# A change to a kernel

A Trainium2 kernel in raw Bass. Each change is traced through the code before it is run; then its result is given, and at the end why.

## The inputs

From the reference program:

~~~python
D_MODEL = 1024
BATCH = 1
SEQ = 512
DEPTH = 1
MEM_LEN = 256
SSM_WIDTH = 512
SSM_GROUP = 16
SSM_GROUPS = SSM_WIDTH // SSM_GROUP
SSM_STATE = 64
SSM_DT_MIN = 1e-3
SSM_DT_MAX = 1e-1
SSM_EIG_CLIP = -1e-4
N_HEADS = 16
N_KV_HEADS = 4
HEAD_DIM = 64
GQA_GROUP = N_HEADS // N_KV_HEADS
CMP_BLOCK = 32
CMP_STRIDE = 16
CMP_HIDDEN = 256
SLC_BLOCK = 64
SLC_TOP_N = 8
WINDOW = 512
Q_BLOCK = 64
SEL_BIG = 1e9
X_HEADS = 4
X_HEAD_DIM = D_MODEL // X_HEADS
D_FF = 256 * ((8 * D_MODEL + 3 * 256 - 1) // (3 * 256))
DEEPNORM_ALPHA = (2.0 * DEPTH) ** 0.25
DEEPNORM_BETA = (8.0 * DEPTH) ** -0.25
LN_EPS = 1e-5
Q_WIDTH = N_HEADS * HEAD_DIM
KV_WIDTH = 2 * N_KV_HEADS * HEAD_DIM
IN_SPLITS = (SSM_WIDTH, Q_WIDTH, KV_WIDTH, KV_WIDTH, KV_WIDTH, 3 * N_HEADS, 2 * D_MODEL)
IN_WIDTH = sum(IN_SPLITS)
kernel_name = "hybrid_s5_nsa_deepnorm_layer"
~~~

The reference program's inputs, by name, type and shape:

~~~text
x: float32 [1, 512, 1024]
mem: float32 [1, 256, 1024]
ln_emb_g: float32 [1024]
ln_emb_b: float32 [1024]
w_in: float32 [1, 1024, 5168]
ssm_a_re: float32 [1, 32, 64]
ssm_a_im: float32 [1, 32, 64]
ssm_b_re: float32 [1, 32, 64, 16]
ssm_b_im: float32 [1, 32, 64, 16]
ssm_c_re: float32 [1, 32, 16, 64]
ssm_c_im: float32 [1, 32, 16, 64]
ssm_d: float32 [1, 512]
ssm_log_dt: float32 [1, 32]
ssm_w_glu: float32 [1, 512, 512]
ssm_b_glu: float32 [1, 512]
ssm_w_out: float32 [1, 512, 1024]
cmp_pos: float32 [1, 2, 32, 64]
cmp_w1: float32 [1, 2, 2048, 256]
cmp_b1: float32 [1, 2, 256]
cmp_w2: float32 [1, 2, 256, 64]
nsa_w_out: float32 [1, 1024, 1024]
w_out: float32 [1, 1024, 1024]
ln1_g: float32 [1, 1024]
ln1_b: float32 [1, 1024]
xattn_w_q: float32 [1, 1024, 1024]
xattn_w_kv: float32 [1, 1024, 2048]
xattn_w_o: float32 [1, 1024, 1024]
ln2_g: float32 [1, 1024]
ln2_b: float32 [1, 1024]
ffn_w_in: float32 [1, 1024, 5632]
ffn_w_out: float32 [1, 2816, 1024]
ln3_g: float32 [1, 1024]
ln3_b: float32 [1, 1024]
~~~

## The kernel

This version passes the check below. Parts that the changes do not touch are left out, as marked.

~~~python
import math
from contextlib import ExitStack
import concourse.bass as bass
from concourse import mybir
ALU = mybir.AluOpType
ACT = mybir.ActivationFunctionType
AX = mybir.AxisListType
F32 = mybir.dt.float32
F32R = mybir.dt.float32r
P = 128
D = 1024
T = 512
KT = D // P
MEM = 256
NG, GC, NS = 32, 16, 64
NGP = NG // 2
CH = 8
NCH = T // CH
NH, NKV, HD = 16, 4, 64
NCMP = 31
DFF = 2816
KF = DFF // P
XH = 4
ALPHA = 2.0 ** 0.25
EPS = 1e-5
MASKED = -1e30
MAX_FLOOR = -1e25
SLOPES = [2.0 ** (-8.0 * (h + 1) / NH) for h in range(NH)]
TWO_PI = 2 * math.pi
PI_A = 6.28125
PI_B = 0.0019340515136719
PI_C = TWO_PI - PI_A - PI_B
ROUND = 1.5 * 2.0 ** 23
C_U, C_Q, C_KVC, C_KVS, C_KVW, C_GN, C_GM = 0, 512, 1536, 2048, 2560, 3072, 3120
STAGES = [("u", 4), ("kvc", 4), ("q", 8), ("k", 4), ("gmixa", 4), ("glu", 2), ("gmixb", 4), ("sso", 4), ("v", 4),
          ("gmixc", 8), ("nsa", 8), ("wx", 16),
          ("xv", 8), ("xq", 8), ("xo", 8), ("fin", 2 * KF), ("fout", KF)]
BLOCKS = {}
UNITS = 4 * NH * 2
SCORE_BANKS = (0, 1, 6)
XSCORE_BANKS, XTURN = (2, 3, 0, 1), 3
DELTA_BANK = (0, 5)
TURN, PV = 8, 10
RING = 10
O_STEP = 11
TURN_BANKS = (2, 3, 7)
def unit(u):
    return 4 * (u // 16 % 2) + u % 16 // 4, u // 2 % 2, u % 2, 3 - u // 32
# ... lines 49 to 52 left out
NBLOCKS = _at
FOUR_FROM = BLOCKS["wx"] + 2
def build(nc, I, out):
    KB = 1024
    BASE = 16512
    RG = 72 * KB
    RX = 104 * KB
    RC = 202 * KB
    def at(name, shape, off, dt=F32):
        return nc.alloc_sbuf_tensor_at(name, shape, dt, offset=BASE + int(off))
# ... lines 63 to 66 left out
    hF = at("hF", [P, KT, T], 24 * KB)
    hHi = at("hHi", [P, KT, T], 40 * KB, F32R)
    hLo = at("hLo", [P, KT, T], 56 * KB, F32R)
    G = at("G", [P, 2 * KT, T], RX)
    ident = at("ident", [P, P], RC)
    mean_w = at("mean_w", [P, P], RC + 512)
    alpha_w = at("alpha_w", [P, P], RC + 512)
    vecT = at("vecT", [P, 72], RC + 1024)
    ET = at("ET", [P, 2, 8, NGP], RC + 1536)
    gates = at("gates", [P, 4, 3 * NH], RC + 3072)
# ... lines 77 to 84 left out
    sums = at("sums", [P, 2, 3, NH], c2 + 384)
# ... lines 86 to 101 left out
    LP = at("LP", [P, 2, 8, NGP], RG + 24 * KB)
    LD = at("LD", [P, 2, 8, NGP], RG + 25 * KB)
    FP = at("FP", [P, 2, 8, NGP], RG + 26 * KB)
# ... lines 105 to 114 left out
    H = at("H", [P, 2, NGP, NCH + 1], RX + 48 * KB)
    Ptmp = at("Ptmp", [P, NGP, CH, GC], RX + 48 * KB)
    UT = at("UT", [P, NG, NCH], RX + 57 * KB)
# ... lines 118 to 126 left out
    gLo = at("gLo", [P, 4, T], RX + 89 * KB, F32R)
    yF = at("yF", [P, 4, T], RX + 48 * KB)
    yHi = at("yHi", [P, 4, T], RX + 40 * KB, F32R)
    yLo = at("yLo", [P, 4, T], RX + 57 * KB, F32R)
    kqT = at("kqT", [P, 16, T], RG)
    qT, kvcT, kT = kqT[:, 0:8, :], kqT[:, 8:12, :], kqT[:, 12:16, :]
    gateT = G[0:3 * NH, 15, :]
    VA = at("VA", [P, 4, 512], RX + 32 * KB)
    Xc = at("Xc", [P, 2, NKV + 1, T], RX + 40 * KB)
    w1 = at("w1", [P, 2, 16, 256], RX + 65 * KB)
    w2 = at("w2", [P, 2, 2, 2 * HD], RX + 60 * KB)
    wg = at("wg", [P, KT, 3 * NH], RX + 62 * KB)
    hidK = at("hidK", [P, 2, NKV, 32], RX + 97 * KB)
    hidV = at("hidV", [P, 2, NKV, 4, 32], RX + 65 * KB)
    kS = at("kS", [P, 4, T], RG + 16 * KB)
    PTr = [at(f"PTr{i}", [P, T], RX + (40 + 2 * i) * KB) for i in range(4)]
    Tc = [at(f"Tc{i}", [P, NH, 32], RX + (52 + 2 * i) * KB) for i in range(2)]
    dist = at("dist", [P, T], RX + 56 * KB)
    Sr = [at(f"Sr{i}", [P, T], RX + (64 + 2 * i) * KB) for i in range(RING)]
# ... lines 146 to 155 left out
    sq = [at(f"sq{i}", [P, T], RX + (90 + 2 * i) * KB) for i in range(4)]
# ... lines 157 to 176 left out
    with ctx:
        def sem(name):
            return ctx.enter_context(nc.semaphore(name))
        bank = [ctx.enter_context(nc.psum_tensor(f"bank{i}", [P, 512], F32)) for i in range(8)]
        w_landed = [sem(f"w_landed{r}") for r in range(4)]
        w_hi_ready, w_lo_ready, w_used = sem("w_hi_ready"), sem("w_lo_ready"), sem("w_used")
# ... lines 183 to 208 left out
        v_ready, gate_done, gate_ready = sem("v_ready"), sem("gate_done"), sem("gate_ready")
        gate_sig, gate_turned = sem("gate_sig"), sem("gate_turned")
# ... lines 211 to 223 left out
        xc_ready, sq_ready, var_done, var_ready, sd_ready, nrm_ready, hf_ready = (
            sem("xc_ready"), sem("sq_ready"), sem("var_done"), sem("var_ready"),
            sem("sd_ready"), sem("nrm_ready"), sem("hf_ready"))
# ... lines 227 to 231 left out
        ssum_ready = sem("ssum_ready")
# ... lines 233 to 245 left out
        def rows(w):
            return w.rearrange("(k p) n -> p k n", p=P)
        TA = {"kvc": 2, "q": 6, "k": 14, "gmixa": 18, "gmixb": 22, "gmixc": 26}
        TA_END = 34
        TD = {"sso": 2, "nsa": 10, "wx": 18, "xq": 34, "xo": 42, "fout": 50}
        GM = {"gmixa": 0, "gmixb": 4, "gmixc": 8}
        def hi_of(c):
            return whi_late[c % 4] if c >= FOUR_FROM else whi[c % 2]
        def at_step(i, times, c):
            return c if i is None else i * times + c
        @block.sync
        def _(sp_):
            for a in range(4):
                sp_.dma_start(xtok[:, a, :], I["x"][0, a * P:(a + 1) * P, :]).then_inc(x_landed[a], 16)
            def load(c, i, dst, src):
                if i is not None or c >= 4:
                    sp_.wait_ge(w_used, at_step(i, 4, c - 3))
                for half in range(2):
                    sp_.dma_start(dst[half], src[half]).then_inc(w_landed[c % 4], 16)
            def by_k(c, src):
                nk = src.shape[1]
                dst = wraw[c % 4][:, :].rearrange("p (k n) -> p k n", k=nk)
                return [dst[:, 0:nk // 2], dst[:, nk // 2:nk]], [src[:, 0:nk // 2], src[:, nk // 2:nk]]
            def column_tile(c, i, w, c0):
                load(c, i, *by_k(c, rows(w)[:, :, bass.ds(c0, P)]))
            def row_tile(c, i, w, r0, c0):
                dst = [wraw[c % 4][:, 512 * e:512 * e + 512] for e in range(2)]
                load(c, i, dst, [w[bass.ds(r0, P), c0 + 512 * e:c0 + 512 * e + 512] for e in range(2)])
            def column_tiles(name, w, c0, tiles=None):
                b0 = BLOCKS[name]
                if tiles is None and dict(STAGES)[name] == 8:
                    with sp_.Fori(0, 2) as i:
                        for j in range(4):
                            column_tile(b0 + j, i, w, i * (4 * P) + (P * j + c0))
                else:
                    for t in tiles or range(dict(STAGES)[name]):
                        column_tile(b0 + t, None, w, P * t + c0)
            def row_tiles(name, w, c0):
                b0, count = BLOCKS[name], dict(STAGES)[name]
                with sp_.Fori(0, count // 4) as i:
                    for j in range(4):
                        row_tile(b0 + j, i, w, i * (4 * P) + P * j, c0)
                for t in range(count // 4 * 4, count):
                    row_tile(b0 + t, None, w, P * t, c0)
            def u_block(b):
                c = BLOCKS["u"] + b
                load(c, None, *by_k(c, rows(w_in)[:, 2 * b:2 * b + 2, C_U:C_U + 512]))
# ... lines 293 to 331 left out
            for z in range(2):
                for e in range(2):
# ... lines 334 to 336 left out
                    sp_.dma_start(dst[64:128, :, 0:T - 1], src[:, :, 1:T]).then_inc(xc_landed, 16)
            sp_.dma_start(wg[:, :, :], rows(w_in)[:, :, C_GN:C_GN + 3 * NH]).then_inc(wg_landed, 16)
            for e in range(2):
                for z in range(2):
# ... lines 341 to 366 left out
        def _(act):
# ... lines 368 to 376 left out
            def split(c, i=None):
                act.wait_ge(w_landed[c % 4], at_step(i, 32, c // 4 * 32 + 32))
                if i is not None or c >= 2:
                    act.wait_ge(w_used, at_step(i, 4, c - 3 if c >= FOUR_FROM + 2 else c - 1))
                act.activation(hi_of(c)[:, :], wraw[c % 4][:, :], ACT.Copy).then_inc(w_hi_ready, 1)
            def split_ahead(name):
                b0 = BLOCKS[name] + 3
                with act.Fori(0, dict(STAGES)[name] // 4) as i:
                    for j in range(4):
                        split(b0 + j, i)
            def square(n, m):
                act.wait_ge(xc_ready, KT * (n - 1) + m + 1)
                if m >= 4:
                    act.wait_ge(ssum_ready, 6 * (n - 1) + max(m - 4, 1))
                act.activation(sq[m % 4][:, :], xc[:, m, :], ACT.Square).then_inc(sq_ready, 1)
            def delta_square(n):
                act.wait_ge(delta_ready, n)
                act.activation(hsum[:, :], bank[DELTA_BANK[n - 1]][:, :], ACT.Square).then_inc(dsq_ready, 1)
            def deviation(n):
                act.wait_ge(var_ready, n)
                act.activation(rstd[:, :], rstd[:, :], ACT.Sqrt).then_inc(sd_ready, 1)
            def o_hi(a, g):
                a.wait_ge(pv_done, 16 * (g + 1))
                a.activation(hHi[:, 4 * (g % 2):4 * (g % 2) + 4, (3 - g // 2) * P:(4 - g // 2) * P],
                             bank[4 + g % 2][:, :].rearrange("p (k n) -> p k n", k=4), ACT.Copy).then_inc(ohi_ready, 1)
            def xo_hi(a, h):
                for dt in range(2):
                    a.wait_ge(xo_done, 2 * h + dt + 1)
                    a.activation(xoHi[:, 2 * h + dt, :], bank[6 + dt][:, :], ACT.Copy).then_inc(xohi_ready, 1)
            def h_hi(a, n, m, col):
                a.wait_ge(nrm_ready, KT * (n - 1) + m + 1)
                a.activation(hHi[:, m, :], xc[:, m, :], ACT.Identity, scale=vecT[:, col + m:col + m + 1],
                             bias=vecT[:, col + 8 + m:col + 9 + m]).then_inc(hhi_ready, 1)
                a.activation(hF[:, m, :], xc[:, m, :], ACT.Identity, scale=vecT[:, col + m:col + m + 1],
                             bias=vecT[:, col + 8 + m:col + 9 + m]).then_inc(hf_ready, 1)
# ... lines 412 to 416 left out
            for k in range(KT):
                act.wait_ge(hf0_ready, k + 1)
                act.activation(hHi[:, k, :], hF[:, k, :], ACT.Copy).then_inc(hhi_ready, 1)
                if k == 3:
                    split(1)
# ... lines 422 to 439 left out
            def key_tile(name, t, row, scale=None):
                c = BLOCKS[name] + t
                split(c + 2)
                act.wait_ge(w_used, c + 1)
                if scale is None:
                    act.activation(kqT[:, row + t, :], bank[t % 2][:, :], ACT.Copy).then_inc(tile_act, 1)
                else:
                    act.activation(kqT[:, row + t, :], bank[t % 2][:, :], ACT.Identity, scale=scale).then_inc(tile_act, 1)
            def gate_tile(name, t):
                c = BLOCKS[name] + t
                split(c + 2)
                act.wait_ge(w_used, c + 1)
                act.activation(G[:, GM[name] + t, :], bank[t % 2][:, :], ACT.Sigmoid).then_inc(tile_act, 1)
            for t in range(4):
                key_tile("kvc", t, 8)
# ... lines 455 to 487 left out
            for m in range(4):
                act.activation(yF[:, m, :], bank[2 + m][:, :], ACT.Sigmoid, bias=vecT[:, 64 + m:65 + m]).then_inc(glu_sig, 1)
            act.dma_start(w1[:, :, :, :], I["cmp_w1"][0].rearrange("z (r p) e -> p z r e", p=P)).then_inc(w1_landed, 16)
            for m in range(4):
# ... lines 492 to 494 left out
                gate_tile("gmixb", t)
            for b in range(4):
                split(BLOCKS["sso"] + b + 2)
            for b in range(4):
                split(BLOCKS["v"] + b + 2)
            act.wait_ge(gate_done, 1)
            act.activation(gateT, bank[6][0:3 * NH, :], ACT.Sigmoid).then_inc(gate_sig, 1)
            for j in range(4):
                act.wait_ge(hidb_ready, j + 1)
                src = bank[2 + j][:, 0:NKV * NCMP].rearrange("p (h n) -> p h n", h=NKV)
                if j < 2:
                    dst = hidK[:, j, :, 0:NCMP]
                else:
# ... lines 508 to 511 left out
            def compressed_exp(qi):
                act.wait_ge(tc_ready, qi + 1)
                act.activation(Tc[qi % 2][:, :, :], Tc[qi % 2][:, :, :], ACT.Exp).then_inc(pc_ready, 1)
            compressed_exp(0)
            for t in range(2, 8):
# ... lines 517 to 519 left out
                act.wait_ge(w_used, c + 1)
                act.activation(G[:, GM["gmixc"] + t, :], bank[t % 2][:, :], ACT.Sigmoid).then_inc(tile_act, 1)
                if t in (3, 5, 6):
                    compressed_exp({3: 1, 5: 2, 6: 3}[t])
# ... lines 524 to 541 left out
            for stage in ("nsa", "wx"):
                if stage == "wx":
                    for j in range(4):
                        act.wait_ge(mem_turned, j + 1)
                        act.activation(memHi[:, 2 * j:2 * j + 2, :], bank[2 + j][:, :].rearrange(
                            "p (k n) -> p k n", k=2), ACT.Copy).then_inc(memhi_ready, 1)
                    for j in range(3):
                        split(BLOCKS["wx"] + 1 + j)
                    for j in range(15):
                        split(BLOCKS["wx"] + 4 + j)
                        for m in {9: (0, 1, 2, 3), 11: (4, 5), 13: (6,), 14: (7,)}.get(j, ()):
                            square(1, m)
                else:
                    for t in range(KT + 1):
                        if t < KT:
                            split(BLOCKS["nsa"] + t + 1)
                        if t >= 1:
                            act.wait_ge(mf_ready, t)
# ... lines 560 to 573 left out
                act.activation(xP[n % 4][:, :], bank[XSCORE_BANKS[n % 4]][:, 0:MEM], ACT.Exp, bias=xmax[:, n % 4:n % 4 + 1],
                               accum_out=xsum[:, n % 4:n % 4 + 1]).then_inc(xexp_done, 1)
                if qi == 3 and h >= 1:
                    xo_hi(act, h - 1)
            xo_hi(act, XH - 1)
            for t in range(8):
                split(BLOCKS["xo"] + t + 3)
                for m in {5: (0, 1, 2, 3), 6: (4, 5), 7: (6, 7)}.get(t, ()):
                    square(2, m)
            delta_square(2)
            deviation(2)
            for m in range(KT):
                h_hi(act, 2, m, 32)
            for i, name in enumerate(("ln3_g", "ln3_b")):
                act.dma_start(row3[i][:, :], I[name][0:1, :].to_broadcast([P, D])).then_inc(row3_landed, 16)
            b0 = BLOCKS["fin"]
            def gate_split(i, t):
                split(b0 + 2 * t + 3, i)
            def hidden_hi(i, t, which):
                act.wait_ge(sf_ready, i * 2 + (t + 3))
                act.activation(sHi[:, i * 2 + t, :], sF[which][:, :], ACT.Copy).then_inc(shi_ready, 1)
            def silu(i, t):
                split(b0 + 2 * t + 4, i)
                act.wait_ge(w_used, at_step(i, 4, b0 + 2 * t + 1))
                act.wait_ge(sf_ready, at_step(i, 2, t + 1))
                act.activation(sg[t][:, :], bank[2 * t][:, :], ACT.Silu).then_inc(sg_ready, 1)
# ... lines 600 to 612 left out
            def scale_row(a):
                act.wait_ge(rstd3_ready, a + 1)
                act.activation(otok[a][:, 0:512], otok[a][:, 0:512], ACT.Identity, scale=sd3[:, a:a + 1]).then_inc(
                    norm3_done, 1)
# ... lines 617 to 623 left out
        def _(pool):
            steps = [0]
            def link(ins):
                steps[0] += 1
                ins.then_inc(pool_step, 1)
                pool.wait_ge(pool_step, steps[0])
            link(pool.memset(ident[:, :], 0.0))
            pool.affine_select(out=ident[:, :], in_=ident[:, :], compare_op=ALU.not_equal, fill=1.0, base=0,
                               pattern=[[-1, P]], channel_multiplier=1).then_inc(ident_ready, 1)
            pool.memset(mean_w[:, :], 1.0 / D).then_inc(pool_const, 1)
            link(pool.iota(cdist[:, :, :], [[-P, 4], [16, 32]], base=31, channel_multiplier=-1,
                           allow_small_or_imprecise_dtypes=True))
            link(pool.affine_select(out=cdist[:, :, :], in_=cdist[:, :, :], compare_op=ALU.is_ge, fill=MASKED, base=-31,
                                    pattern=[[P, 4], [-16, 32]], channel_multiplier=1))
            def lo(c, i=None):
                pool.wait_ge(w_hi_ready, at_step(i, 4, c + 1))
                pool.tensor_tensor(wlo[c % 4][:, :], wraw[c % 4][:, :], hi_of(c)[:, :].bitcast(F32),
                                   ALU.subtract).then_inc(w_lo_ready, 1)
            def lo_range(first, end):
                with pool.Fori(0, (end - first) // 4) as i:
                    for j in range(4):
                        lo(first + j, i)
                for c in range(end - (end - first) % 4, end):
                    lo(c)
            def h_lo(m, count):
                pool.wait_ge(hhi_ready, count + m + 1)
                if count:
                    pool.wait_ge(hf_ready, count - KT + m + 1)
                pool.tensor_tensor(hLo[:, m, :], hF[:, m, :], hHi[:, m, :].bitcast(F32), ALU.subtract).then_inc(
                    hlo_ready, 1)
            lo(0)
# ... lines 655 to 668 left out
            for u in range(UNITS):
# ... lines 670 to 672 left out
                pool.tensor_scalar(Sr[u % RING][:, 0:n], Sr[u % RING][:, 0:n], winv[:, u // 2 % 4, e:e + 1],
                                   gates[:, qi, 3 * h + 1 + br:3 * h + 2 + br], ALU.mult, ALU.mult).then_inc(scaled, 1)
            lo(BLOCKS["nsa"] + 1)
            lo_range(BLOCKS["nsa"] + 2, FOUR_FROM)
# ... lines 677 to 689 left out
        def _(dve):
            steps = [0]
            def link(ins):
                steps[0] += 1
                ins.then_inc(dve_step, 1)
                dve.wait_ge(dve_step, steps[0])
            def tt(o, a, b, op):
                return dve.tensor_tensor(o, a, b, op)
# ... lines 698 to 705 left out
            dve.wait_ge(ident_ready, 1)
            dve.tensor_copy(rep16[:, :, :], ident[0:GC, None, 0:GC].to_broadcast([GC, 8, GC])).then_inc(rep_ready, 1)
            for a in range(4):
                dve.wait_ge(x_landed[a], 16)
# ... lines 710 to 739 left out
            for part in (PI_A, PI_B, PI_C):
                link(dve.scalar_tensor_tensor(out=v["th"], in0=v["k"], scalar=-part, in1=v["th"], op0=ALU.mult, op1=ALU.add))
            dve.tensor_scalar(v["th"], v["th"], 3.1415925, -3.1415925, ALU.min, ALU.max).then_inc(angle_ready, 1)
            dve.wait_ge(sin_ready, 2)
            dve.wait_ge(mag_ready, 1)
# ... lines 745 to 761 left out
            def cmul(dst, d0, n, a, a0, y):
                x = [a[:, ri, a0:a0 + n, :] for ri in range(2)]
                y = [part[:, None, :].to_broadcast([P, n, NGP]) for part in y]
                tt(cm[0][:, 0:n, :], x[0], y[0], ALU.mult)
                tt(cm[1][:, 0:n, :], x[1], y[1], ALU.mult)
                tt(cm[2][:, 0:n, :], x[0], y[1], ALU.mult)
                link(tt(cm[3][:, 0:n, :], x[1], y[0], ALU.mult))
                tt(dst[:, 0, d0:d0 + n, :], cm[0][:, 0:n, :], cm[1][:, 0:n, :], ALU.subtract)
                link(tt(dst[:, 1, d0:d0 + n, :], cm[2][:, 0:n, :], cm[3][:, 0:n, :], ALU.add))
            def power(t, i):
                return t[:, 0, i, :], t[:, 1, i, :]
# ... lines 773 to 823 left out
            def advance(c1, c0, n, e):
                def col(c):
                    return H[:, :, :, c:c + 8 * (n - 1) + 1:8]
                cur, prev = col(c1), col(c0)
                er = ET[:, 0, e, :][:, None, :, None].to_broadcast([P, 2, NGP, n])
                ei = ET[:, 1, e, :][:, :, None].to_broadcast([P, NGP, n])
                tt(st1[:, :, :, 0:n], prev, er, ALU.mult)
                tt(st2[:, 0, :, 0:n], prev[:, 1], ei, ALU.mult)
                link(tt(st2[:, 1, :, 0:n], prev[:, 0], ei, ALU.mult))
                link(tt(cur, cur, st1[:, :, :, 0:n], ALU.add))
                tt(cur[:, 0], cur[:, 0], st2[:, 0, :, 0:n], ALU.subtract)
                link(tt(cur[:, 1], cur[:, 1], st2[:, 1, :, 0:n], ALU.add))
# ... lines 836 to 885 left out
            for j in range(4):
                dve.wait_ge(hid_done, j + 1)
                tt(hidb[:, j:j + 1], bank[2 + j][:, NKV * NCMP:NKV * NCMP + 1], vecT[:, 68 + j:69 + j], ALU.add).then_inc(
                    hidb_ready, 1)
            dve.memset(hidV[:, :, :, :, NCMP:32], 0.0).then_inc(hid_padded, 1)
            dve.wait_ge(gate_turned, 1)
            dve.tensor_copy(gates[:, :, :], bank[7][:, 0:4 * 3 * NH].rearrange("p (a n) -> p a n", a=4)).then_inc(
                gate_ready, 1)
            dve.memset(kcT[:, :, :, :], 0.0)
            link(dve.memset(Vbd[:, :, :, :], 0.0))
            dve.wait_ge(kc_done, 1)
            for e in range(2):
                last = dve.tensor_copy(kcT[64 * e:64 * e + 64, :, e, :], bank[6][64 * e:64 * e + 64, 0:P].rearrange(
                    "p (h n) -> p h n", h=NKV))
# ... lines 900 to 906 left out
            def o_lo(g):
                dve.wait_ge(ohi_ready, g + 1)
                dst = slice(4 * (g % 2), 4 * (g % 2) + 4), slice((3 - g // 2) * P, (4 - g // 2) * P)
                tt(hLo[:, dst[0], dst[1]], bank[4 + g % 2][:, :].rearrange("p (k n) -> p k n", k=4),
                   hHi[:, dst[0], dst[1]].bitcast(F32), ALU.subtract).then_inc(olo_ready, 1)
            def compressed_scores(qi):
                dve.wait_ge(cscore_done, qi + 1)
                if qi >= 2:
                    dve.wait_ge(cturned, qi - 1)
                t = Tc[qi % 2]
                link(tt(t[:, :, :], bank[6 + qi % 2][:, :].rearrange("p (h n) -> p h n", h=NH),
                        cdist[:, 3 - qi, None, :].to_broadcast([P, NH, 32]), ALU.add))
                link(dve.tensor_reduce(cmax[:, :], t[:, :, :], AX.X, ALU.max))
                link(dve.tensor_scalar(cmax[:, :], cmax[:, :], MAX_FLOOR, None, ALU.max))
                link(tt(t[:, :, :], t[:, :, :], cmax[:, :, None].to_broadcast([P, NH, 32]), ALU.subtract))
                tt(t[:, :, :], t[:, :, :], slope_row[:, :, None].to_broadcast([P, NH, 32]), ALU.mult).then_inc(tc_ready, 1)
            def compressed_sums(qi):
                dve.wait_ge(pc_ready, qi + 1)
                t = Tc[qi % 2]
                link(dve.tensor_reduce(wcmp[:, :], t[:, :, :], AX.X, ALU.add))
                link(dve.tensor_scalar(wcmp[:, :], wcmp[:, :], 1e-30, None, ALU.max))
                link(dve.reciprocal(wcmp[:, :], wcmp[:, :]))
                if qi == 0:
                    dve.wait_ge(gate_ready, 1)
                link(tt(wcmp[:, :], wcmp[:, :], gates[:, 3 - qi, 0:3 * NH:3], ALU.mult))
                tt(t[:, :, :], t[:, :, :], wcmp[:, :, None].to_broadcast([P, NH, 32]), ALU.mult).then_inc(csum_ready, 1)
            def compressed_copy(qi):
                dve.wait_ge(cturned, qi + 1)
                dve.tensor_copy(PTc[qi][:, :, :], bank[6 + qi % 2][:, :].rearrange("p (h n) -> p h n", h=NKV)).then_inc(
                    ptc_ready, 1)
# ... lines 937 to 988 left out
                tt(memLo[:, 2 * j:2 * j + 2, :], bank[2 + j][:, :].rearrange("p (k n) -> p k n", k=2),
                   memHi[:, 2 * j:2 * j + 2, :].bitcast(F32), ALU.subtract).then_inc(memlo_ready, 1)
            def residual(n, t, c, after):
                dve.wait_ge(w_used, c + 1)
                dve.scalar_tensor_tensor(out=hF[:, t, :], in0=hF[:, t, :], scalar=ALPHA, in1=bank[t % 2][:, :],
                                         op0=ALU.mult, op1=ALU.add).then_inc(tile_dve, 1)
                three, six = 3 * (n - 1), 6 * (n - 1)
                if t in (1, 2, 3):
                    dve.wait_ge(tile_dve, after)
                    if t >= 2:
                        dve.wait_ge(half_ready, three + t - 1)
                    tt(hsum[:, :], hsum[:, :] if t >= 2 else hF[:, 0, :], hF[:, t, :], ALU.add).then_inc(half_ready, 1)
                if t == 4:
                    dve.wait_ge(shift_ready, n)
# ... lines 1003 to 1006 left out
                    shifted(t)
                if t >= 5:
                    dve.wait_ge(xc_ready, KT * (n - 1) + t + 1)
                    if t >= 6:
                        dve.wait_ge(delta_sum, three + t - 5)
                    tt(hsum[:, :], hsum[:, :] if t >= 6 else xc[:, 4, :], xc[:, t, :], ALU.add).then_inc(delta_sum, 1)
                for m in {5: (1, 2, 3), 6: (4, 5, 6)}.get(t, ()):
                    dve.wait_ge(sq_ready, KT * (n - 1) + m + 1)
                    if m >= 2:
                        dve.wait_ge(ssum_ready, six + m - 1)
                    tt(ssum[:, :], ssum[:, :] if m >= 2 else sq[0][:, :], sq[m % 4][:, :], ALU.add).then_inc(ssum_ready, 1)
            def shifted(m):
                dve.scalar_tensor_tensor(out=xc[:, m, :], in0=bank[6][:, :], scalar=-2.0, in1=hF[:, m, :],
                                         op0=ALU.mult, op1=ALU.add).then_inc(xc_ready, 1)
            def normalize(n, between):
                def recentre(m):
                    tt(xc[:, m, :], xc[:, m, :], bank[DELTA_BANK[n - 1]][:, :], ALU.subtract).then_inc(ctr_ready, 1)
# ... lines 1024 to 1037 left out
            def stream_lo(m):
                dve.wait_ge(hf_ready, m + 1)
                dve.wait_ge(hhi_ready, KT + m + 1)
                tt(hLo[:, m, :], hF[:, m, :], hHi[:, m, :].bitcast(F32), ALU.subtract).then_inc(hlo_ready, 1)
            b0 = BLOCKS["wx"]
            for t in range(KT):
# ... lines 1044 to 1060 left out
            def xo_lo(h):
                for dt in range(2):
                    dve.wait_ge(xohi_ready, 2 * h + dt + 1)
                    tt(xoLo[:, 2 * h + dt, :], bank[6 + dt][:, :], xoHi[:, 2 * h + dt, :].bitcast(F32),
                       ALU.subtract).then_inc(xolo_ready, 1)
            NX = 4 * XH
# ... lines 1067 to 1090 left out
            normalize(2, lambda m: None)
            dve.tensor_scalar(alpha_w[:, :], ident[:, :], ALPHA, None, ALU.mult).then_inc(alpha_ready, 1)
            b0 = BLOCKS["fin"]
            with dve.Fori(0, KF // 2) as i:
# ... lines 1095 to 1121 left out
        def _(pe):
            def mm(o, w, a, start, stop):
                return pe.matmul(o, w, a, start=start, stop=stop)
            def mm3(o, w_hi, w_lo, a_hi, a_lo, start, stop):
                mm(o, w_hi, a_hi, start, False)
                mm(o, w_hi, a_lo, False, False)
                return mm(o, w_lo, a_hi, False, stop)
            def dense_tile(c, bk, a_hi, a_lo, i=None, n=T, made=None):
                pe.wait_ge(w_lo_ready, at_step(i, 4, c + 1))
                for k in range(KT):
                    if made:
                        pe.wait_ge(*made(k))
                    w = slice(P * k, P * k + P)
                    last = mm3(bank[bk][:, 0:n], hi_of(c)[:, w], wlo[c % 4][:, w], a_hi[:, k, :], a_lo[:, k, :],
                               k == 0, k == KT - 1)
                last.then_inc(w_used, 1)
            def tile_stage(name, a_hi, a_lo, freed, base, n=T, made=None, after={}):
                b0, count = BLOCKS[name], dict(STAGES)[name]
                def tile(i, t):
                    pe.wait_ge(freed, at_step(i, 4, base + t - 1))
                    dense_tile(b0 + t, t % 2, a_hi, a_lo, i, n, made if t == 0 else None)
                if after:
                    for t in range(count):
                        tile(None, t)
                        if t in after:
                            after[t]()
                else:
                    with pe.Fori(0, count // 4) as i:
                        for t in range(4):
                            tile(i, t)
            def front_tile(name, t):
                pe.wait_ge(tile_act, TA[name] + t - 1)
                dense_tile(BLOCKS[name] + t, t % 2, hHi, hLo)
# ... lines 1155 to 1175 left out
            pe.wait_ge(rep_ready, 1)
            mm(bank[7][:, 0:NG], rep16[:, :, :].rearrange("p j c -> p (j c)"), dT[:, :], True, True).then_inc(dcol_done, 1)
            pe.wait_ge(c_landed, 64)
            for ri in range(2):
# ... lines 1180 to 1184 left out
            for b in range(4):
                hi, lo = whi[(BLOCKS["u"] + b) % 2], wlo[(BLOCKS["u"] + b) % 4]
                pe.wait_ge(w_lo_ready, BLOCKS["u"] + b + 1)
                for kk in range(2):
                    k = 2 * b + kk
# ... lines 1190 to 1239 left out
                def y_out(gp, e):
                    return bank[2 + 2 * (q % 2) + e][64 * e:64 * e + 64, P * (gp % 4):P * (gp % 4) + P]
# ... lines 1242 to 1261 left out
            for b in range(2):
                hi, lo = whi[(BLOCKS["glu"] + b) % 2], wlo[(BLOCKS["glu"] + b) % 4]
                pe.wait_ge(w_lo_ready, BLOCKS["glu"] + b + 1)
                for kk in range(2):
                    for m in range(4):
# ... lines 1267 to 1275 left out
            for t in range(KT):
                b = BLOCKS["sso"] + t // 2
                hi, lo = whi[b % 2], wlo[b % 4]
                pe.wait_ge(w_lo_ready, b + 1)
                if t >= 2:
                    pe.wait_ge(tile_dve, TD["sso"] + t - 1)
                for k in range(4):
                    w = slice(256 * k + P * (t % 2), 256 * k + P * (t % 2) + P)
                    last = mm3(bank[t % 2][:, :], hi[:, w], lo[:, w], yHi[:, k, :], yLo[:, k, :], k == 0, k == 3)
                last.then_inc(w_used if t % 2 else sso_tile, 1)
            for b in range(4):
                hi, lo = whi[(BLOCKS["v"] + b) % 2], wlo[(BLOCKS["v"] + b) % 4]
                pe.wait_ge(w_lo_ready, BLOCKS["v"] + b + 1)
                for kk in range(2):
                    k = 2 * b + kk
                    w = slice(512 * kk, 512 * kk + 512)
                    for a in range(4):
                        tok = slice(P * a, P * a + P)
                        last = mm3(bank[2 + a][:, :], hHi[:, k, tok], hLo[:, k, tok], hi[:, w], lo[:, w],
                                   k == 0, k == KT - 1)
                last.then_inc(w_used, 1)
            pe.wait_ge(wg_landed, 16)
            for k in range(KT):
                last = mm(bank[6][0:3 * NH, :], wg[:, k, :], hF[:, k, :], k == 0, k == KT - 1)
            last.then_inc(gate_done, 1)
            pe.wait_ge(w1_landed, 16)
            pe.wait_ge(xc_landed, 8 * 16)
            pe.wait_ge(pos_ready, 1)
            pe.wait_ge(v_ready, 4)
            for j in range(4):
                for r in range(16):
                    last = mm(bank[2 + j][:, 0:(NKV + 1) * NCMP], w1[:, j // 2, r, P * (j % 2):P * (j % 2) + P],
                              Xc[:, j // 2, :, 2 * r:2 * r + 16 * (NCMP - 1) + 1:16], r == 0, r == 15)
                last.then_inc(hid_done, 1)
            pe.wait_ge(gate_sig, 1)
            for a in range(4):
                last = pe.transpose(bank[7][:, 3 * NH * a:3 * NH * a + 3 * NH], gateT[:, P * a:P * a + P],
                                    ident[0:3 * NH, 0:3 * NH])
            last.then_inc(gate_turned, 1)
            pe.wait_ge(tile_dve, TD["sso"] + 8)
            front_tile("gmixc", 0)
            pe.wait_ge(w2_landed, 4 * 16)
            pe.wait_ge(hid_ready, 4)
            pe.wait_ge(hid_padded, 1)
            pe.wait_ge(gate_ready, 1)
            for kk in range(2):
                last = mm(bank[6][:, 0:P], w2[:, 0, kk, :], hidK[:, kk, :, :], kk == 0, kk == 1)
            last.then_inc(kc_done, 1)
            for h in range(NKV):
                for kk in range(2):
                    last = mm(bank[7][:, HD * h:HD * h + HD], hidV[:, kk, h, :, :].rearrange("p g n -> p (g n)"),
                              w2[:, 1, kk, 0:HD], kk == 0, kk == 1)
            last.then_inc(vc_done, 1)
            front_tile("gmixc", 1)
            def compressed_scores(qi):
                if qi >= 2:
                    pe.wait_ge(ptc_ready, qi - 1)
                for m in range(8):
                    last = mm(bank[6 + qi % 2][:, 64 * m:64 * m + 64], qT[:, m, P * (3 - qi):P * (3 - qi) + P],
                              kcT[:, m // 2, :, :], True, True)
                last.then_inc(cscore_done, 1)
            def compressed_turn(qi):
                pe.wait_ge(csum_ready, qi + 1)
                for kv in range(NKV):
                    last = pe.transpose(bank[6 + qi % 2][:, P * kv:P * kv + P], Tc[qi % 2][:, 4 * kv:4 * kv + 4, :].rearrange(
                        "p h n -> p (h n)"), ident[:, :])
                last.then_inc(cturned, 1)
# ... lines 1343 to 1361 left out
            for u in range(UNITS + PV):
# ... lines 1363 to 1383 left out
                if 0 <= w < UNITS and w % 2 == 1:
# ... lines 1385 to 1395 left out
                    for kt in range(qi + 1):
                        for e in range(2):
                            last = mm(bank[4 + w // 16 % 2][64 * e:64 * e + 64, c:c + P], VA[:, kt, vcol:vcol + HD],
                                      PTr[(w - 1 + e) % 4][:, P * kt:P * kt + P], False, br == 1 and kt == qi)
                    last.then_inc(pv_done, 2)
            tile_stage("nsa", hHi, hLo, tile_dve, TD["nsa"], made=lambda k: (olo_ready, 7 + k // 4))
            pe.wait_ge(mem_landed, 16)
            for j in range(4):
                for kk in range(2):
                    for a in range(2):
                        c = 256 * kk + P * a
                        last = pe.transpose(bank[2 + j][:, c:c + P], memF[:, a, P * (2 * j + kk):P * (2 * j + kk) + P],
                                            ident[:, :])
                last.then_inc(mem_turned, 1)
            def shift(n):
                pe.wait_ge(pool_const, 1)
                pe.wait_ge(half_ready, 3 * n)
                mm(bank[6][:, :], mean_w[:, :], hsum[:, :], True, True).then_inc(shift_ready, 1)
            def variance(n):
                pe.wait_ge(ssum_ready, 6 * n)
                mm(bank[7][:, :], mean_w[:, :], ssum[:, :], True, False)
                pe.wait_ge(delta_sum, 3 * n)
                mm(bank[DELTA_BANK[n - 1]][:, :], mean_w[:, :], hsum[:, :], True, True).then_inc(delta_ready, 1)
                pe.wait_ge(sq_ready, KT * n)
                mm(bank[7][:, :], mean_w[:, :], sq[3][:, :], False, True).then_inc(var_done, 1)
            b0 = BLOCKS["wx"]
            for t in range(KT):
                pe.wait_ge(tile_dve, TD["wx"] + (2 * t - 3 if t >= 2 else t - 1))
                dense_tile(b0 + 2 * t, t % 2, mHi, mLo, made=(lambda k: (mlo_ready, k + 1)) if t == 0 else None)
                if t == 4:
                    shift(1)
                if t >= 2:
                    pe.wait_ge(tile_dve, TD["wx"] + 2 * t - 2)
                else:
                    pe.wait_ge(memlo_ready, 4)
                dense_tile(b0 + 2 * t + 1, 2 + t % 2, memHi, memLo, n=MEM)
            variance(1)
            pe.wait_ge(tile_dve, TD["xq"])
            for k in range(KT):
                hi, lo = hi_of(BLOCKS["xv"] + k), wlo[(BLOCKS["xv"] + k) % 4]
                pe.wait_ge(w_lo_ready, BLOCKS["xv"] + k + 1)
                for a in range(2):
                    tok = slice(P * a, P * a + P)
                    for half in range(2):
                        w = slice(512 * half, 512 * half + 512)
                        last = mm3(bank[2 + 2 * a + half][:, :], memHi[:, k, tok], memLo[:, k, tok], hi[:, w],
                                   lo[:, w], k == 0, k == KT - 1)
                last.then_inc(w_used, 1)
            pe.wait_ge(ctr_ready, KT)
            tile_stage("xq", hHi, hLo, tile_dve, TD["xq"], made=lambda k: (hlo_ready, KT + k + 1))
            pe.wait_ge(xv_ready, 1)
            pe.wait_ge(tile_dve, TD["xo"])
            NX = 4 * XH
            for n in range(NX + XTURN + 1):
                if n < NX:
# ... lines 1451 to 1453 left out
                    for kk in range(2):
                        last = mm(bank[XSCORE_BANKS[n % 4]][:, 0:MEM], qx[:, 2 * h + kk, P * qi:P * qi + P], kxT[:, 2 * h + kk, :],
                                  kk == 0, kk == 1)
                    last.then_inc(xs_done, 1)
# ... lines 1458 to 1481 left out
            def gate_up(i, t):
                pe.wait_ge(sf_ready, i * 2 + (t + 1))
                for s in range(2):
                    c = b0 + 2 * t + s
                    pe.wait_ge(w_lo_ready, i * 4 + (c + 1))
                    for k in range(KT):
                        w = slice(P * k, P * k + P)
                        last = mm3(bank[2 * t + s][:, :], hi_of(c)[:, w], wlo[c % 4][:, w], hHi[:, k, :], hLo[:, k, :],
                                   k == 0, k == KT - 1)
                    last.then_inc(w_used, 1)
            for k in range(KT):
                w = slice(P * k, P * k + P)
                pe.wait_ge(hhi_ready, 2 * KT + k + 1)
                for s in range(2):
                    pe.wait_ge(w_lo_ready, b0 + s + 1)
                    mm(bank[s][:, :], hi_of(b0 + s)[:, w], hHi[:, k, :], k == 0, False)
                    mm(bank[s][:, :], wlo[(b0 + s) % 4][:, w], hHi[:, k, :], False, False)
# ... lines 1499 to 1509 left out
            for a in (2, 3, 0, 1):
                if a == 0:
                    pe.wait_ge(sf_ready, KF + 2)
                for half in range(2):
                    for m in range(4):
                        mm(bank[2 * a + half][:, P * m:P * m + P], hF[:, 4 * half + m, P * a:P * a + P], alpha_w[:, :],
                           m == 0, False)
            pe.wait_ge(slo_ready, KF)
            b0 = BLOCKS["fout"]
            def down(k, a, half, stop=False):
                c = b0 + k
                tok, w = slice(P * a, P * a + P), slice(512 * half, 512 * half + 512)
                return mm3(bank[2 * a + half][:, :], sHi[:, k, tok], sLo[:, k, tok], hi_of(c)[:, w], wlo[c % 4][:, w],
                           False, stop)
            for k in range(KF - 2):
                pe.wait_ge(w_lo_ready, b0 + k + 1)
                for a in range(4):
                    for half in range(2):
                        last = down(k, a, half)
                last.then_inc(w_used, 1)
            pe.wait_ge(w_lo_ready, NBLOCKS)
            for a in range(4):
                for half in range(2):
                    down(KF - 2, a, half)
                    down(KF - 1, a, half, True).then_inc(fout_done, 1)
_INS = ['x', 'mem', 'ln_emb_g', 'ln_emb_b', 'w_in', 'ssm_a_re', 'ssm_a_im', 'ssm_b_re', 'ssm_b_im', 'ssm_c_re',
        'ssm_c_im', 'ssm_d', 'ssm_log_dt', 'ssm_w_glu', 'ssm_b_glu', 'ssm_w_out', 'cmp_pos', 'cmp_w1', 'cmp_b1',
        'cmp_w2', 'nsa_w_out', 'w_out', 'ln1_g', 'ln1_b', 'xattn_w_q', 'xattn_w_kv', 'xattn_w_o', 'ln2_g', 'ln2_b',
        'ffn_w_in', 'ffn_w_out', 'ln3_g', 'ln3_b']
def kernel(**inputs):
    import numpy as np
    import concourse.bacc as bacc
    from concourse.bass_utils import run_bass_kernel_spmd as run
    nc = bacc.Bacc("TRN2", target_bir_lowering=False, num_devices=1)
    arrays, tensors = {}, {}
    for name in _INS:
        a = np.ascontiguousarray(inputs[name])
        arrays[f"in_{name}"] = a
        tensors[name] = nc.dram_tensor(f"in_{name}", a.shape, mybir.dt.from_np(a.dtype), kind="ExternalInput").ap()
    out = nc.dram_tensor("out_0", (1, T, D), F32, kind="ExternalOutput").ap()
# ... lines 1550 to 1553 left out
~~~

## The check

Each version is built for the chip and then run in the instruction-level simulator with its race detector on. The run must end, and the outputs must be finite and agree with the reference within bounds. A version can fail by a data race, a semaphore race, a deadlock, NaN or inf, wrong values, a read of memory that it has not written, or a refusal by the build. The simulator fills memory that was never written with NaN and refuses most reads of bytes that still belong to an earlier tile.

## Change 1, to the kernel above

~~~diff
--- before.py
+++ after.py
@@ -130,7 +130,7 @@
     yLo = at("yLo", [P, 4, T], RX + 57 * KB, F32R)
     kqT = at("kqT", [P, 16, T], RG)
     qT, kvcT, kT = kqT[:, 0:8, :], kqT[:, 8:12, :], kqT[:, 12:16, :]
-    gateT = G[0:3 * NH, 15, :]
+    gateT = G[:, 15, :]
     VA = at("VA", [P, 4, 512], RX + 32 * KB)
     Xc = at("Xc", [P, 2, NKV + 1, T], RX + 40 * KB)
     w1 = at("w1", [P, 2, 16, 256], RX + 65 * KB)
@@ -387,7 +387,7 @@
             def square(n, m):
                 act.wait_ge(xc_ready, KT * (n - 1) + m + 1)
                 if m >= 4:
-                    act.wait_ge(ssum_ready, 6 * (n - 1) + max(m - 4, 1))
+                    act.wait_ge(ssum_ready, 5 * (n - 1) + max(m - 4, 1))
                 act.activation(sq[m % 4][:, :], xc[:, m, :], ACT.Square).then_inc(sq_ready, 1)
             def delta_square(n):
                 act.wait_ge(delta_ready, n)
@@ -498,7 +498,9 @@
             for b in range(4):
                 split(BLOCKS["v"] + b + 2)
             act.wait_ge(gate_done, 1)
-            act.activation(gateT, bank[6][0:3 * NH, :], ACT.Sigmoid).then_inc(gate_sig, 1)
+            for e in range(2):
+                rows_e, tok = slice(64 * e, 64 * e + 3 * NH), slice(256 * e, 256 * e + 256)
+                act.activation(gateT[rows_e, tok], bank[6][rows_e, tok], ACT.Sigmoid).then_inc(gate_sig, 1)
             for j in range(4):
                 act.wait_ge(hidb_ready, j + 1)
                 src = bank[2 + j][:, 0:NKV * NCMP].rearrange("p (h n) -> p h n", h=NKV)
@@ -548,9 +550,10 @@
                     for j in range(3):
                         split(BLOCKS["wx"] + 1 + j)
                     for j in range(15):
+                        for m in {9: (0, 1, 2, 3), 11: (4, 5), 13: (6,)}.get(j, ()):
+                            square(1, m)
                         split(BLOCKS["wx"] + 4 + j)
-                        for m in {9: (0, 1, 2, 3), 11: (4, 5), 13: (6,), 14: (7,)}.get(j, ()):
-                            square(1, m)
+                    square(1, 7)
                 else:
                     for t in range(KT + 1):
                         if t < KT:
@@ -577,9 +580,10 @@
                     xo_hi(act, h - 1)
             xo_hi(act, XH - 1)
             for t in range(8):
+                for m in {5: (0, 1, 2, 3), 6: (4, 5), 7: (6,)}.get(t, ()):
+                    square(2, m)
                 split(BLOCKS["xo"] + t + 3)
-                for m in {5: (0, 1, 2, 3), 6: (4, 5), 7: (6, 7)}.get(t, ()):
-                    square(2, m)
+            square(2, 7)
             delta_square(2)
             deviation(2)
             for m in range(KT):
@@ -992,7 +996,7 @@
                 dve.wait_ge(w_used, c + 1)
                 dve.scalar_tensor_tensor(out=hF[:, t, :], in0=hF[:, t, :], scalar=ALPHA, in1=bank[t % 2][:, :],
                                          op0=ALU.mult, op1=ALU.add).then_inc(tile_dve, 1)
-                three, six = 3 * (n - 1), 6 * (n - 1)
+                three, five = 3 * (n - 1), 5 * (n - 1)
                 if t in (1, 2, 3):
                     dve.wait_ge(tile_dve, after)
                     if t >= 2:
@@ -1010,10 +1014,10 @@
                     if t >= 6:
                         dve.wait_ge(delta_sum, three + t - 5)
                     tt(hsum[:, :], hsum[:, :] if t >= 6 else xc[:, 4, :], xc[:, t, :], ALU.add).then_inc(delta_sum, 1)
-                for m in {5: (1, 2, 3), 6: (4, 5, 6)}.get(t, ()):
+                for m in {5: (1, 2, 3), 6: (4, 5)}.get(t, ()):
                     dve.wait_ge(sq_ready, KT * (n - 1) + m + 1)
                     if m >= 2:
-                        dve.wait_ge(ssum_ready, six + m - 1)
+                        dve.wait_ge(ssum_ready, five + m - 1)
                     tt(ssum[:, :], ssum[:, :] if m >= 2 else sq[0][:, :], sq[m % 4][:, :], ALU.add).then_inc(ssum_ready, 1)
             def shifted(m):
                 dve.scalar_tensor_tensor(out=xc[:, m, :], in0=bank[6][:, :], scalar=-2.0, in1=hF[:, m, :],
@@ -1296,7 +1300,9 @@
                 last.then_inc(w_used, 1)
             pe.wait_ge(wg_landed, 16)
             for k in range(KT):
-                last = mm(bank[6][0:3 * NH, :], wg[:, k, :], hF[:, k, :], k == 0, k == KT - 1)
+                for e in range(2):
+                    tok = slice(256 * e, 256 * e + 256)
+                    last = mm(bank[6][64 * e:64 * e + 3 * NH, tok], wg[:, k, :], hF[:, k, tok], k == 0, k == KT - 1)
             last.then_inc(gate_done, 1)
             pe.wait_ge(w1_landed, 16)
             pe.wait_ge(xc_landed, 8 * 16)
@@ -1307,10 +1313,11 @@
                     last = mm(bank[2 + j][:, 0:(NKV + 1) * NCMP], w1[:, j // 2, r, P * (j % 2):P * (j % 2) + P],
                               Xc[:, j // 2, :, 2 * r:2 * r + 16 * (NCMP - 1) + 1:16], r == 0, r == 15)
                 last.then_inc(hid_done, 1)
-            pe.wait_ge(gate_sig, 1)
+            pe.wait_ge(gate_sig, 2)
             for a in range(4):
-                last = pe.transpose(bank[7][:, 3 * NH * a:3 * NH * a + 3 * NH], gateT[:, P * a:P * a + P],
-                                    ident[0:3 * NH, 0:3 * NH])
+                rows_e = slice(64 * (a // 2), 64 * (a // 2) + 3 * NH)
+                last = pe.transpose(bank[7][:, 3 * NH * a:3 * NH * a + 3 * NH], gateT[rows_e, P * a:P * a + P],
+                                    ident[rows_e, rows_e])
             last.then_inc(gate_turned, 1)
             pe.wait_ge(tile_dve, TD["sso"] + 8)
             front_tile("gmixc", 0)
@@ -1412,8 +1419,10 @@
                 pe.wait_ge(half_ready, 3 * n)
                 mm(bank[6][:, :], mean_w[:, :], hsum[:, :], True, True).then_inc(shift_ready, 1)
             def variance(n):
-                pe.wait_ge(ssum_ready, 6 * n)
+                pe.wait_ge(ssum_ready, 5 * n)
                 mm(bank[7][:, :], mean_w[:, :], ssum[:, :], True, False)
+                pe.wait_ge(sq_ready, KT * (n - 1) + 7)
+                mm(bank[7][:, :], mean_w[:, :], sq[2][:, :], False, False)
                 pe.wait_ge(delta_sum, 3 * n)
                 mm(bank[DELTA_BANK[n - 1]][:, :], mean_w[:, :], hsum[:, :], True, True).then_inc(delta_ready, 1)
                 pe.wait_ge(sq_ready, KT * n)
@@ -1429,7 +1438,6 @@
                 else:
                     pe.wait_ge(memlo_ready, 4)
                 dense_tile(b0 + 2 * t + 1, 2 + t % 2, memHi, memLo, n=MEM)
-            variance(1)
             pe.wait_ge(tile_dve, TD["xq"])
             for k in range(KT):
                 hi, lo = hi_of(BLOCKS["xv"] + k), wlo[(BLOCKS["xv"] + k) % 4]
@@ -1441,6 +1449,8 @@
                         last = mm3(bank[2 + 2 * a + half][:, :], memHi[:, k, tok], memLo[:, k, tok], hi[:, w],
                                    lo[:, w], k == 0, k == KT - 1)
                 last.then_inc(w_used, 1)
+                if k == 0:
+                    variance(1)
             pe.wait_ge(ctr_ready, KT)
             tile_stage("xq", hHi, hLo, tile_dve, TD["xq"], made=lambda k: (hlo_ready, KT + k + 1))
             pe.wait_ge(xv_ready, 1)
@@ -1521,16 +1531,20 @@
                 tok, w = slice(P * a, P * a + P), slice(512 * half, 512 * half + 512)
                 return mm3(bank[2 * a + half][:, :], sHi[:, k, tok], sLo[:, k, tok], hi_of(c)[:, w], wlo[c % 4][:, w],
                            False, stop)
-            for k in range(KF - 2):
+            for k in range(KF - 3):
                 pe.wait_ge(w_lo_ready, b0 + k + 1)
                 for a in range(4):
                     for half in range(2):
                         last = down(k, a, half)
                 last.then_inc(w_used, 1)
-            pe.wait_ge(w_lo_ready, NBLOCKS)
+            pe.wait_ge(w_lo_ready, NBLOCKS - 1)
             for a in range(4):
                 for half in range(2):
+                    down(KF - 3, a, half)
                     down(KF - 2, a, half)
+                if a == 0:
+                    pe.wait_ge(w_lo_ready, NBLOCKS)
+                for half in range(2):
                     down(KF - 1, a, half, True).then_inc(fout_done, 1)
 _INS = ['x', 'mem', 'ln_emb_g', 'ln_emb_b', 'w_in', 'ssm_a_re', 'ssm_a_im', 'ssm_b_re', 'ssm_b_im', 'ssm_c_re',
         'ssm_c_im', 'ssm_d', 'ssm_log_dt', 'ssm_w_glu', 'ssm_b_glu', 'ssm_w_out', 'cmp_pos', 'cmp_w1', 'cmp_b1',
~~~

### Trace

1. The hunks, in order.
- `gateT` becomes `G[:, 15, :]`, all 128 partitions.
- `square`: the `ssum_ready` stride goes from 6 to 5 per norm.
- Gate sigmoid: two activations, rows 0:48 on tokens 0:256 and rows 64:112 on tokens 256:512. `gate_sig` gets 2.
- ACT `wx` and `xo` loops: squares move before the split, and square 7 after the loop.
- `residual`: the `ssum` adds stop at m=5, so there are 5 increments.
- Gate matmul: two column tiles of bank 6.
- Gate transposes: `gateT[rows_e, ...]` with `ident[rows_e, rows_e]` into bank 7, after a wait for 2.
- `variance`: an extra matmul of `sq[2]`; `variance(1)` moves behind `xv` k=0.
- `fout`: the loop ends at KF-3, and the last three blocks are in the tail.

2. Gate matmul. `bank[6][64 * e:64 * e + 3 * NH, tok]` gives partitions 0:48 and 64:112, with 256 columns each. K is 128 for both, so both span all rows of the array and differ only in column tile. Could the second `start` clear the first group's bits? The Trainium skill's PSUM page makes a zero region the bank times the written quadrants: quadrants 0 and 1 for e=0, 2 and 3 for e=1. They are disjoint. The same page lets different column tiles write one bank. `gate_done` sits on the last matmul, k=7 and e=1. Closed.

3. Sigmoids. ACT waits for `gate_done` 1, then reads exactly the two written blocks and writes G rows 0:48 and 64:112 of row 15. Both starts are legal and input and output start on the same partition. PE waits `gate_sig` 2, which needs both increments. Bank 6 is next written by the `kc_done` group, behind that wait. The later `gmixc` tile 7 overwrites G row 15 in a printed `G[:, GM["gmixc"] + t, :]`, after `w_used` increments that PE issues behind the transposes. Closed.

4. Transposes, data. For a=0 and 1, `rows_e` is 0:48 and the tokens 0:256. For a=2 and 3 it is 64:112 and tokens 256:512. These are the written bytes. `ident[64:112, 64:112]` is a 48 by 48 identity, and both operands start at partition 64. Values are right if each transpose runs alone.

5. Transposes, array placement. Is there a conflict between a=1 and a=2? Before, all four contracted over partitions 0:48, one row position. Now a=0 and 1 take rows from 0 and a=2 and 3 take rows from 64: two different row tiles. All four write `bank[7][:, 3 * NH * a:...]`, all 128 partitions of one bank, columns 0:48, 48:96, 96:144 and 144:192. The Trainium skill's PSUM page says that different row tiles cannot access one bank at the same time, that software must synchronise them, and that such writes of one tiling mode into one bank and quadrant raise `PSUM_COLLISION`. The tensor engine page says that matmuls in distinct row groups run concurrently, starting about 4 ns apart. Between a=1 and a=2 there is no wait; the only increment is `last.then_inc(gate_turned, 1)`. Starting and completing in program order does not stop overlap. The suspicion stays open as a fault.

6. Comparison with other printed row or column splits. The PV matmuls write one bank at `64 * e`, but their K is the full 128, so they are column tiles only. `y_out` puts e in different banks, `bank[2 + 2 * (q % 2) + e]`. `kcT` is zeroed and filled per half, so its contraction stays 128 deep. None of these shows two row tiles sharing a bank. Nothing printed closes step 5.

7. `sq` ring. m=4 waits `ssum_ready` 1 and overwrites `sq[0]`, read by add 1. m=5 waits 1 (`sq[1]`, add 1). m=6 waits 2 (`sq[2]`, add 2). m=7 waits 3 (`sq[3]`, add 3). For n=2 the base is 5, matching five adds, m=1 to 5. DVE's chain waits `five + m - 1`: for n=2 and m=2 that is 6, the first add of that norm. `variance` waits 5n. It then needs sq 6, at `KT * (n - 1) + 7` = 7 or 15, and sq 7, at 8 or 16. Bank 7 accumulates squares 0 to 5, 6 and 7, with start, middle and stop. Values are complete. Part of `residual` and `normalize` is left out; a remaining use of `six` cannot be seen.

8. `wx` deadlock check. At j=9 splits reach wx+12, and squares 0 to 3 need `xc_ready` 4, hence residual 4 and `shift(1)` after tile wx+8. Ready. At j=11 splits reach wx+14; squares 4 and 5 need residual 5, tile wx+10. At j=13 splits reach wx+16; square 6 needs residual 6, tile wx+12. DVE at t=6 waits for square 5 only, which j=11 supplies. At j=14 split(wx+18) waits `w_used` wx+15, so tile wx+14 done, whose split was at j=10. Square 7 then needs residual 7, the same tile. No cycle.

9. `variance(1)` after `xv` k=0. That block is wx+16, split at j=12, before any wait for the delta. PE has passed `tile_dve` 34, so bank 0 is free, and `xv` uses banks 2 to 5. Whether the last `tile_dve` increment precedes `normalize`'s wait lies in left-out lines; nothing printed contradicts it.

10. `xo`. At t=5 splits reach xo+7; squares 0 to 3 need tile xo+4. At t=6 squares 4 and 5 need xo+5. At t=7 square 6 needs xo+6, with splits to xo+9. Square 7 follows. No cycle.

11. `fout`. k runs 0 to 18, then a wait for NBLOCKS-1 covers k=19 and 20, and a wait for NBLOCKS inside a=0 covers k=21. The last load and split wait `w_used` NBLOCKS-4, which is b0+18; the loop delivers b0+19. Each bank's stop matmul is still k=21, and `fout_done` keeps its order. Closed.

12. Weighing. Counts, values and waits agree everywhere else. The one fault that the printed lines support is step 5: transposes from row tiles 0 and 64 into bank 7 with nothing between them, a PSUM bank conflict. Whether the simulator's detector tracks two row tiles of one engine is not stated, which leaves real room for a pass. The forecast is a bank conflict at the gate transposes.

Verdict before the run: it fails with a data race (chance of passing: 42 in 100).

### Result

The version failed with a data race.

~~~text
PsumBankConflict: PSUM bank conflict (core 0): PE WRITE(bank7) and the earlier PE WRITE(bank7) both use PSUM bank 7, partitions 0-31, and nothing orders them: the earlier instruction is PE instruction #1330 and engine PE is only synchronized with PE instructions through #1264. PSUM collision: two Tensor Engine matmuls from different row tiles (stationary operands at SBUF partitions 0 and 64, tiling mode 64x128) write the same PSUM bank quadrant (partitions 0-127 and 0-127) without ordering. The PE array runs different row tiles of one tiling mode concurrently; on trn2 this is NRT error 1004 (PSUM_COLLISION) at 4 or more fp32 columns per matmul and silently wrong sums at 1-2 columns.
Prior Instruction I-6145 :  PE Matmult out=[dt.float32@bank7_set+48:[[512, 128], [1, 48]]] in=[dt.float32@ident_65_set:[[128, 48], [1, 48]], dt.float32@G_64_set+7808:[[8192, 48], [1, 128]]] start_tensor_calc=True stop_tensor_calc=True is_transpose=True tile_size=(64, 128) tile_position=(0, 0) 
Current Instruction I-6146 :  PE Matmult out=[dt.float32@bank7_set+96:[[512, 128], [1, 48]]] in=[dt.float32@ident_65_set+8256:[[128, 48], [1, 48]], dt.float32@G_64_set+532224:[[8192, 48], [1, 128]]] start_tensor_calc=True stop_tensor_calc=True is_transpose=True tile_size=(64, 128) tile_position=(64, 0) 
~~~

## Trying a fix

Step 5 of the trace found this: I-6145 is the transpose of a=1 at `tile_position` (64-row tile) 0, I-6146 that of a=2 at 64, both in bank 7. PE must wait for a=1 to complete before a=2; `gate_sig` already brackets these transposes.

~~~diff
--- before.py
+++ after.py
@@ -1319,4 +1319,7 @@
                 last = pe.transpose(bank[7][:, 3 * NH * a:3 * NH * a + 3 * NH], gateT[rows_e, P * a:P * a + P],
                                     ident[rows_e, rows_e])
+                if a == 1:
+                    last.then_inc(gate_sig, 1)
+                    pe.wait_ge(gate_sig, 3)
             last.then_inc(gate_turned, 1)
             pe.wait_ge(tile_dve, TD["sso"] + 8)
~~~

PE adds a third `gate_sig` increment on the a=1 transpose and waits for 3 before a=2, so the two row tiles are ordered. The transposes a=2 and a=3 share one row tile, and `gate_turned` still counts 1. The extra increment comes after PE's wait for 2, so it races with nothing printed. The remaining risk is a later fault hidden by the first, in the shortened square sums or the moved `variance(1)`, whose neighbours are partly left out. Chance of passing: 84 in 100.

The patched version passed the check.

The run confirms that ordering a=1 before a=2 removes the conflict and that the extra `gate_sig` count does no harm in the simulator; the patched version was not run on a chip. The patch cures the fault and keeps every part of the change; it gives up only the overlap of those two transposes. One correction: `gate_sig` does not bracket the transposes. Before the patch it only preceded them; `gate_turned` followed.

## Why change 1 failed

The deciding rule, from the Trainium skill's PSUM page, is that different row tiles may not access one bank at the same time, and that software must order them. Before the change every `gateT` slice started at partition 0, so there was one row tile and queue order sufficed. A chip would meet this fault: the page measured error 1004 at four or more fp32 columns, and each transpose writes `3 * NH` columns.

The trace in hindsight. Step 5 decided it, with the right pair and the right rule. One false detail: step 8 says DVE at t=6 "waits for square 5 only"; `6: (4, 5)` makes it wait for squares 4 and 5, `sq_ready` 5 and then 6. Both come at j=11, so the finding of no cycle stands.

The result settles step 12's doubt: the checker does track row tiles of one engine. The patched version keeps the `ssum`, `variance`, `xo` and `fout` edits, so those closures hold in the simulator. Steps 7 and 9 left parts of `residual` and `normalize` open, and step 6 saw only part of the `y_out` code. Step 11's split wait comes from the printed `split`; its `fout` calls are left out.

To carry over. When a change moves some matmul or transpose operands to another start partition with a contraction of 64 rows or fewer, check whether any with no wait between them now sit in different row tiles of one tiling mode and still write the same PSUM bank and quadrant; TensorE program order does not keep those writes from overlapping, so if they stay there, a wait for the earlier one's completion or an explicit drain must stand before the later one.
